# A change to a kernel

A Trainium2 kernel in Tile. Each change is traced through the code before it is run; then its result is given, and at the end why.

## The inputs

From the reference program:

~~~python
D_MODEL = 1024
BATCH = 1
SEQ = 1024
DEPTH = 1
DEC_BATCH = 8
DEC_SEQ = 1
PAST_LEN = 4096
PAGE_SIZE = 128
GDN_HEADS = 8
GDN_DK = 128
GDN_DV = 128
GDN_CONV = 4
GDN_CHUNK = 64
GDN_QK = GDN_HEADS * GDN_DK
GDN_V = GDN_HEADS * GDN_DV
GDN_CONV_CH = 2 * GDN_QK + GDN_V
SWA_Q_HEADS = 16
SWA_KV_HEADS = 4
SWA_GROUP = SWA_Q_HEADS // SWA_KV_HEADS
SWA_HD = 64
SWA_Q = SWA_Q_HEADS * SWA_HD
SWA_KV = SWA_KV_HEADS * SWA_HD
WINDOW = 128
D_FF = 2816
FFN_CONV = 3
IN_WIDTHS = (GDN_CONV_CH, GDN_V, GDN_HEADS, GDN_HEADS, SWA_Q, SWA_KV, SWA_KV, D_MODEL, D_MODEL)
IN_WIDTH = GDN_CONV_CH + GDN_V + 2 * GDN_HEADS + SWA_Q + 2 * SWA_KV + 2 * D_MODEL
EPS = 1e-6
kernel_name = "hybrid_gdn_swa_convffn_adaln_step"
_drawn_inputs = setup_inputs
def setup_inputs(seed: int = 0) -> dict:
    key = jax.random.key(seed)
    ks = jax.random.split(key, 32)
    f32 = jnp.float32
    D = D_MODEL
    def nrm(k, shape, s=1.0):
        return jax.random.normal(k, shape, f32) * s
    dt = jnp.exp(jax.random.uniform(ks[12], (DEPTH, GDN_HEADS), f32, math.log(1e-3), math.log(1e-1)))
    return {
        'x_prompt': nrm(ks[0], (BATCH, SEQ, D)),
        'x_sample': nrm(ks[1], (DEC_BATCH, DEC_SEQ, D)),
        'c_prompt': nrm(ks[2], (BATCH, D)),
        'c_sample': nrm(ks[3], (DEC_BATCH, D)),
        'state_gdn_S': nrm(ks[4], (DEPTH, DEC_BATCH, GDN_HEADS, GDN_DK, GDN_DV), 0.1),
        'state_gdn_conv': nrm(ks[5], (DEPTH, DEC_BATCH, GDN_CONV - 1, GDN_CONV_CH)),
        'cache_swa_k': nrm(ks[6], (DEPTH, DEC_BATCH, WINDOW, SWA_KV_HEADS, SWA_HD)),
        'cache_swa_v': nrm(ks[7], (DEPTH, DEC_BATCH, WINDOW, SWA_KV_HEADS, SWA_HD)),
        'state_ffn_conv': nrm(ks[8], (DEPTH, DEC_BATCH, FFN_CONV - 1, D_FF)),
        'w_mod': nrm(ks[9], (DEPTH, D, 6 * D), 0.5 * D ** -0.5),
        'b_mod': nrm(ks[10], (DEPTH, 6 * D), 0.02),
        'norm1_w': 1.0 + nrm(ks[11], (DEPTH, D), 0.05),
        'norm2_w': 1.0 + nrm(ks[13], (DEPTH, D), 0.05),
        'w_in': nrm(ks[14], (DEPTH, D, IN_WIDTH), D ** -0.5),
        'gdn_conv_w': nrm(ks[15], (DEPTH, GDN_CONV, GDN_CONV_CH), GDN_CONV ** -0.5),
        'gdn_a_log': jnp.log(jax.random.uniform(ks[16], (DEPTH, GDN_HEADS), f32, 1.0, 16.0)),
        'gdn_dt_bias': dt + jnp.log(-jnp.expm1(-dt)),
        'gdn_onorm_w': 1.0 + nrm(ks[17], (DEPTH, GDN_DV), 0.05),
        'w_gdn_out': nrm(ks[18], (DEPTH, GDN_V, D), GDN_V ** -0.5),
        'swa_sinks': nrm(ks[19], (DEPTH, SWA_Q_HEADS)),
        'w_swa_out': nrm(ks[20], (DEPTH, SWA_Q, D), SWA_Q ** -0.5),
        'w_o': nrm(ks[21], (DEPTH, D, D), D ** -0.5),
        'w_ffn_gate': nrm(ks[22], (DEPTH, D, D_FF), D ** -0.5),
        'w_ffn_up': nrm(ks[23], (DEPTH, D, D_FF), D ** -0.5),
        'ffn_conv_w': nrm(ks[24], (DEPTH, FFN_CONV, D_FF), FFN_CONV ** -0.5),
        'ffn_conv_b': nrm(ks[25], (DEPTH, D_FF), 0.02),
        'w_ffn_down': nrm(ks[26], (DEPTH, D_FF, D), D_FF ** -0.5),
        'final_norm_w': 1.0 + nrm(ks[27], (D,), 0.05),
    }
def setup_inputs(seed=0):
    import zlib
    import numpy as np
    out = dict(_drawn_inputs(seed))
    spreads = {}
    factors = {'gdn_onorm_w': 8.0, 'swa_sinks': 8.0, 'ffn_conv_b': 8.0}
    for name, (base, spread) in spreads.items():
        noise = np.random.default_rng([zlib.crc32(name.encode()), seed]).standard_normal(out[name].shape)
        drawn = base * np.exp(spread * noise) if base else spread * noise
        out[name] = __import__('jax').numpy.asarray(drawn.astype(out[name].dtype))
    for name, factor in factors.items():
        out[name] = (out[name] * factor).astype(out[name].dtype)
    return out
~~~

## The kernel

This version passes the check below. Parts that the changes do not touch are left out, as marked.

~~~python
from contextlib import ExitStack, nullcontext
from itertools import chain, islice
import concourse.bass as bass
import concourse.tile as tile
from concourse import mybir
from concourse.masks import make_identity
from concourse._compat import with_exitstack
F32 = mybir.dt.float32
F32R = mybir.dt.float32r
U32 = mybir.dt.uint32
AF = mybir.ActivationFunctionType
ALU = mybir.AluOpType
AX = mybir.AxisListType
PSUM = bass.MemoryType.PSUM
DRAM = bass.MemoryType.DRAM
P = 128
NP = 1024
NS = 8
NT = NP + NS
KC = 8
H = 8
NCH = 8
# ... lines 23 to 32 left out
KEPT = {"ident", "ones", "mhalf", "phalf", "vecs", "fcw", "mT", "a2"}
# ... lines 34 to 51 left out
class Step:
    def __init__(self, ctx, tc, I, O):
        self.ctx, self.tc, self.nc, self.I, self.O = ctx, tc, tc.nc, I, O
# ... lines 55 to 63 left out
        self.n, self.bufs = 0, {}
        self.lo_engine = None
        self.filler, self.ahead, self.fill_psum = iter(()), False, self.pmf
        self.steps, self.at, self.every = [], 0, 1
    def pool(self, name, bufs, space=None, ctx=None, side=None):
# ... lines 69 to 74 left out
    def t(self, pool, shape, tag, dt=F32, bufs=None):
        self.n += 1
        bufs = self.bufs.setdefault((id(pool), tag), bufs)
        kw = {} if bufs is None else {"bufs": bufs}
        return pool.tile(shape, dt, tag=tag, name=f"{tag}_{self.n}", **kw)
# ... lines 80 to 98 left out
                                fill=0.0, base=0, channel_multiplier=1)
        self.mhalf = self.const([P, 1], "mhalf")
        nc.gpsimd.memset(self.mhalf, -0.5)
        self.phalf = self.const([P, 1], "phalf")
        nc.gpsimd.memset(self.phalf, 0.5)
    def power(self, out, in_, expo):
        e = expo[:in_.shape[0], :]
        self.nc.gpsimd.tensor_tensor(out, in_, e.broadcast_to(list(in_.shape)), op=ALU.pow)
    def split(self, hi, lo, x, eng=None):
        self.nc.scalar.activation(hi, x, AF.Copy)
        (eng or self.nc.vector).tensor_tensor(lo, x, hi.bitcast(F32), op=ALU.subtract)
    def load_split(self, pool, shape, src, tags, bufs, raws, home=None, raw=None):
        raw = self.t(*raw[:1], shape, raw[1], bufs=raw[2]) if raw else self.t(pool, shape, "raw", bufs=raws)
        self.w_load = self.nc.sync.dma_start(raw, src)
        hi, lo = (self.t(home or pool, shape, tag, F32R, bufs=None if home else bufs) for tag in tags)
        self.split(hi, lo, raw, self.lo_engine)
        return hi, lo
    def load_w(self, src, width=P, where=None, tags=("wh", "wl"), home=None, raw=None):
        pool, bufs, raws = where or self.where
        return self.load_split(pool, [P, KC, width], src.rearrange("(k p) c -> p k c", p=P), tags, bufs, raws, home, raw)
    def win(self, col, width=P, where=None, **kw):
        return self.load_w(self.I["w_in"][0][:, col:col + width], width, where, **kw)
    def project(self, *args, **kw):
        for _ in self.project_steps(*args, **kw):
            pass
    def project_steps(self, w, X, evac, parts=(0, 1, 2), psum=None, cols=PARTS):
        whi, wlo = w
        for t in parts:
            n = cols[t][1]
            ps = self.t(psum or self.next_mm(), [P, 512], "mm")[:, :n]
            xh, xl = X[t]
            for k in range(KC):
                with self.spaced():
                    self.mm3(ps, whi[:, k, :], wlo[:, k, :], xh[:, k, :], xl[:, k, :], k == 0, k == KC - 1)
                if k < KC - 1:
                    yield
            evac(t, ps)
            yield
    def spaced(self):
        if not self.steps:
            return nullcontext()
        self.at += 1
        i = min(self.at // self.every, len(self.steps))
        return self.tc.issue_after(self.steps[i - 1]) if i else nullcontext()
    def next_mm(self):
        self.turn = (self.turn + 1) % len(self.mm)
        return self.mm[self.turn]
    def mm3(self, ps, whi, wlo, xhi, xlo, first, last, **kw):
        mm = self.nc.tensor.matmul
        mm(ps, whi, xhi, start=first, stop=False, **kw)
        mm(ps, whi, xlo, start=False, stop=False, **kw)
        self.last_mm = mm(ps, wlo, xhi, start=False, stop=last, **kw).ins
    def new_parts(self):
        return [(self.t(self.b1, [P, KC, n], f"b1h{t}", F32R), self.t(self.b1, [P, KC, n], f"b1l{t}", F32R))
                for t, (_, n) in enumerate(PARTS)]
    def transpose(self, out, in_):
        p = in_.shape[0]
        self.nc.tensor.transpose(out, in_, self.ident[:p, :p])
    def vectors(self, pool, psum):
        nc, I = self.nc, self.I
        rows = self.t(pool, [P, 2, P], "pc")
        nc.vector.memset(rows, 0.0)
        nc.scalar.dma_start(rows[0:48, 0, :], I["b_mod"][0].rearrange("(n p) -> n p", p=P))
        nc.scalar.dma_start(rows[48:56, 0, :], I["norm1_w"][0].rearrange("(n p) -> n p", p=P))
        nc.scalar.dma_start(rows[56:64, 0, :], I["norm2_w"][0].rearrange("(n p) -> n p", p=P))
        nc.scalar.dma_start(rows[64:65, 0, :], I["gdn_onorm_w"])
        nc.scalar.dma_start(rows[0:96, 1, :], I["gdn_conv_w"][0].rearrange("j (n p) -> (j n) p", p=P))
        rows2 = self.t(pool, [P, P], "pp")
        nc.sync.dma_start(rows2[0:66, :], I["ffn_conv_w"][0].rearrange("j (n p) -> (j n) p", p=P))
        nc.sync.dma_start(rows2[66:88, :], I["ffn_conv_b"][0].rearrange("(n p) -> n p", p=P))
        ps = self.t(psum, [P, 512], "pt")
        self.transpose(ps[:, 0:65], rows[0:65, 0, :])
        self.transpose(ps[:, 128:224], rows[0:96, 1, :])
        self.transpose(ps[:, 256:344], rows2[0:88, :])
        self.vecs = self.const([P, 65], "vecs")
        nc.vector.tensor_copy(self.vecs, ps[:, 0:65])
        self.bmod, self.n1w, self.n2w = self.vecs[:, 0:48], self.vecs[:, 48:56], self.vecs[:, 56:64]
        self.onw = self.const([P, 1], "onw")
        nc.vector.tensor_scalar_mul(self.onw, self.vecs[:, 64:65], 0.5)
        self.cw = self.const([P, 4, 24], "cw")
        nc.vector.tensor_copy(self.cw, ps[:, 128:224].rearrange("p (j n) -> p j n", j=4))
        self.fcw = self.const([P, 4, FT], "fcw")
        nc.vector.tensor_scalar_mul(self.fcw, ps[:, 256:344].rearrange("p (j n) -> p j n", j=4), 0.5)
    def conditioning(self, pool, psum):
        nc, I = self.nc, self.I
        c = self.t(pool, [9, NP], "qst", bufs=8)
        nc.sync.dma_start(c[0:8, :], I["c_sample"])
        nc.sync.dma_start(c[8:9, :], I["c_prompt"])
        th = self.t(pool, [9, NP], "qst", bufs=8)
        nc.scalar.activation(th, c, AF.Tanh, scale=0.5)
        s2 = self.t(pool, [9, NP], "qst", bufs=8)
        nc.vector.scalar_tensor_tensor(s2, th, 1.0, c, op0=ALU.add, op1=ALU.mult)
        ps = self.t(psum, [P, KC, 9], "pt")
        for k in range(KC):
            self.transpose(ps[:, k, :], s2[:, k * P:(k + 1) * P])
        self.cT = self.t(pool, [P, KC, 32], "cTr", bufs=1)
        nc.gpsimd.memset(self.cT, 0.0)
        nc.vector.tensor_scalar_mul(self.cT[:, :, 0:9], ps, 0.5)
        self.strips = self.t(pool, [P, 9], "strips", bufs=1)
        nc.gpsimd.memset(self.strips, 0.0)
        for j in range(4):
            r = slice(32 * j, 32 * j + 32)
            nc.gpsimd.tensor_copy(self.strips[r], self.ident[r, 32 * j:32 * j + 9])
        self.mT = self.const([P, 48, 9], "mT")
    def late_modulation(self):
        for lo in range(16, 48, 4):
            pool, tags, rtag = self.mod_where
            self.modulation(pool, self.pmf, "mm", lo, tags, rtag)
            yield
    def modulation(self, pool, psum, ptag, lo, tags, rtag):
        nc = self.nc
        ps = self.t(psum, [P, 512], ptag)
        w = self.I["w_mod"][0][:, lo * P:(lo + 4) * P].rearrange("(k p) c -> p k c", p=P)
        for k0 in range(0, KC, 4):
            ws = []
            for k in (k0, k0 + 2):
                tag, bufs = tags[k // 2 % len(tags)]
                ws.append(self.t(pool, [P, 2, 512], tag, bufs=bufs))
                self.mod_load = nc.sync.dma_start(ws[-1], w[:, k:k + 2, :])
            for j in range(4):
                nc.tensor.matmul(ps[32 * j:32 * j + 32], self.cT[:, k0 + j, :], ws[j // 2][:, j % 2, :],
                                 start=k0 == 0, stop=k0 > 0)
        rows = self.t(pool, [P, 512], rtag)
        nc.vector.tensor_copy(rows, ps)
        ps = self.t(psum, [P, 4, 9], ptag)
        for i in range(4):
            nc.tensor.matmul(ps[:, i, :], rows[:, i * P:(i + 1) * P], self.strips, start=True, stop=True)
        nc.vector.tensor_tensor(self.mT[:, lo:lo + 4, :], ps, bc(self.bmod[:, lo:lo + 4], 2, 9), op=ALU.add)
    def norm_scale(self, out, sc, w):
        n = out.shape[1]
        self.nc.vector.scalar_tensor_tensor(out, self.mT[:, sc:sc + n, :], 1.0, bc(w, 2, 9), op0=ALU.add, op1=ALU.mult)
    def token_load(self, pool, src, p, tag):
        x = self.t(pool, [P, NP], tag, bufs={"qst": 8, "raw": 2}.get(tag))
        self.x_load = self.nc.sync.dma_start(x[:p, :], src)
        return x, p
    def token_norm(self, pool, x, p):
        nc, sq = self.nc, self.junk
        ss = self.t(pool, [P, 2], "ss", bufs=3)
        nc.scalar.activation(sq[:p, :], x[:p, :], AF.Square, accum_out=ss[:p, 0:1])
        nc.vector.tensor_scalar(ss[:p, 0:1], ss[:p, 0:1], 1.0 / NP, EPS, op0=ALU.mult, op1=ALU.add)
        self.power(ss[:p, 1:2], ss[:p, 0:1], self.mhalf)
        nc.vector.tensor_scalar_mul(x[:p, :], x[:p, :], ss[:p, 1:2])
        return x
    def load_rows(self, pool, t, tags):
        lo, n = PARTS[t]
        xs = [self.token_load(pool, self.I["x_prompt"][0][lo + c:lo + c + P, :], P, tag)
              for c, tag in zip(range(0, n // P * P, P), tags)]
        if n % P:
            xs.append(self.token_load(pool, self.I["x_sample"].rearrange("b s d -> (b s) d"), NS, tags[-1]))
# ... lines 248 to 250 left out
    def modulate_part(self, pool, psum, t, xs, a, sh, ks=range(KC)):
# ... lines 252 to 256 left out
        if n % P and ks[0] == 0:
            ps = self.t(psum, [P, KC, NS], "pt")
# ... lines 259 to 264 left out
        for k in ks:
            ps = self.t(psum, [P, 512], ("pt", "pv")[k % 2])[:, :np_]
            for c in range(np_ // P):
                self.transpose(ps[:, c * P:(c + 1) * P], xs[c][:, k * P:(k + 1) * P])
            v = self.t(pool, [P, 512], ("pp", "pc")[k % 2], bufs=2)[:, :np_]
# ... lines 270 to 274 left out
    def decays(self, pool, psum):
        nc, I = self.nc, self.I
        pool_, bufs, raws = self.where
# ... lines 278 to 281 left out
        ch = self.t(pool, [32, NT], "vch")
        for t, (lo, n) in enumerate(PARTS):
# ... lines 284 to 288 left out
            nc.scalar.copy(ch[:, lo:lo + n], ps)
        raw2 = self.t(self.pmf, [P, 9, 32], "mm")
        for c in range(9):
            m = P if c < 8 else NS
            self.transpose(raw2[:m, c, :], ch[:, c * P:c * P + m])
        small = carver(self.t(pool, [P, 512], "new", bufs=1), self.t(pool, [P, 64], "dc1", bufs=1))
# ... lines 295 to 299 left out
        with self.tc.issue_after(self.w_load.ins):
# ... lines 301 to 331 left out
        ps = self.t(self.pmf, [P, 512], "mm")
# ... lines 333 to 346 left out
        rows = self.t(pool, [64, 256], "ko", bufs=1)
        nc.vector.tensor_copy(rows, ps2)
        self.drow = self.t(self.dr, [64, 2, P], "drow")
        nc.sync.dma_start(self.drow.rearrange("r a i -> r (a i)"), rows)
# ... lines 351 to 358 left out
    def attention(self, pool, psum):
        nc, I = self.nc, self.I
# ... lines 361 to 363 left out
        with self.tc.issue_after(self.x_load.ins):
# ... lines 365 to 368 left out
        V = self.t(pool, [P, NCH, 256], "V", bufs=1)
# ... lines 370 to 378 left out
        v_out, v_end = self.value_pair(pool, psum, 0, V, vx)
# ... lines 380 to 386 left out
        keys, queries = {0: k0}, {0: q0 + q1}
        self.xrows = self.turn_rows(pool)
        next(self.xrows)
        for g in range(4):
            self.attention_group(pool, psum, g, queries[g], *keys[g // 2][g % 2], V, sink)
            if g < 3:
                self.fill_psum = self.pmm
                for step in ("VQ", "QDFKC", "QHHH")[g]:
                    if step == "V":
                        self.attention_values(pool, psum, 1, V, vx)
                        nc.sync.dma_start(self.O[8][0, 0].rearrange("w g d -> w (g d)"), V[:, 7, :])
                    elif step == "Q":
                        queries[g + 1] = self.attention_queries(pool, 2 * g + 2, 2 * g + 3)
                    elif step == "K":
                        keys[1] = self.attention_keys(pool, 1, kx)
# ... lines 402 to 405 left out
                    elif step == "H":
                        self.later(lambda: next(self.first), 50)
                    else:
                        for _ in range(24):
                            self.later(lambda: next(self.filler), 100)
# ... lines 411 to 421 left out
    def first_head(self, pool):
        self.kqv0 = self.t(self.dr, [3, P, NP], "kqv0")
        for i, (tile_, tag) in enumerate(((8, "wmh"), (0, "wml"), (16, "vch"))):
# ... lines 425 to 428 left out
    def attention_values(self, pool, psum, i, V, vx):
        w = self.win(COL_SV + i * P)
        out, end = self.value_pair(pool, psum, i, V, vx)
        self.project(w, self.h, out)
        end()
    def value_pair(self, pool, psum, i, V, vx):
# ... lines 435 to 438 left out
        def v_end():
            nc.gpsimd.tensor_copy(vx[:, i, :], vch[:, NP:])
            for c0 in (0, 4):
                tp = self.t(psum, [P, 4, P], "pt")
                for c in range(4):
                    self.transpose(tp[:, c, :], vch[:, (c0 + c) * P:(c0 + c + 1) * P])
                nc.vector.tensor_copy(V[:, c0:c0 + 4, i * P:(i + 1) * P], tp)
        return v_out, v_end
    def key_pair(self, pool, i, kx):
# ... lines 448 to 450 left out
        def k_out(t, ps):
            lo, n = PARTS[t]
            np_ = min(n, NP - lo)
            for s in range(2):
                a, b = slice(s * 64, s * 64 + 64), slice(64 - s * 64, 128 - s * 64)
# ... lines 456 to 464 left out
    def attention_keys(self, pool, i, kx):
        keys, k_out = self.key_pair(pool, i, kx)
        self.project(self.win(COL_SK + i * P), self.h, k_out)
        return keys
    def query_pair(self, pool, qt):
        nc = self.nc
        Qp = [self.t(pool, [P, NP], "qst", F32R, bufs=8) for _ in range(2)]
        def q_out(t, ps):
            lo, n = PARTS[t]
            np_ = min(n, NP - lo)
            for r in range(2):
                a, b = slice(r * 64, r * 64 + 64), slice(64 - r * 64, 128 - r * 64)
# ... lines 477 to 483 left out
    def attention_queries(self, pool, *tiles):
        Q = []
# ... lines 486 to 490 left out
    def attention_group(self, pool, psum, g, Q, KH, KL, V, sink):
        nc = self.nc
        for n0 in (0, 4):
            ob = self.t(pool, [P, 2, 512], "obt", bufs=2)
            if 2 * g + n0 // 4 == 6:
                with self.tc.issue_after(self.x_load.ins):
                    self.later(self.sample_keys, 0)
                    self.later(lambda: self.sample_softmax(pool, psum), 0)
            for n in range(n0, n0 + 4):
                self.attention_block(pool, psum, g, n, Q, KH, KL, V, sink[:, 4 * g:4 * g + 4], ob)
                if g == 0 and n < 4:
                    for _ in range(3 if n == 3 else 2):
                        with self.tc.issue_after(self.scored.ins):
                            self.later(lambda: next(self.xrows), 50)
                if g == 3:
                    self.fill_psum = self.pmm
                    for _ in range(2 if n < 6 else 18):
                        with self.tc.issue_after(self.scored.ins):
                            self.later(lambda: next(self.filler), 120)
            for j in range(2):
                nc.sync.dma_start(self.ob[2 * g + j][:, n0 * P:(n0 + 4) * P], ob[:, j])
            for _ in range((2, 1, 1, 1, 2, 1, 0, 0)[2 * g + n0 // 4]):
                with self.tc.issue_after(self.x_load.ins):
                    self.later(lambda: next(self.mods), 100)
    def attention_block(self, pool, psum, g, n, Q, KH, KL, V, sink, ob):
        nc = self.nc
        E = self.t(pool, [P, 4, P], "E", bufs=3)
        lo = max(0, n - 1) * P
        w = (n + 1) * P - lo
        if n == 0:
            nc.gpsimd.memset(E, NEG)
        for half in range(2):
            sc = self.t(psum, [P, 2, 256], "sc", bufs=2)
            for r in range(2):
                q = Q[2 * half + r][:, n * P:(n + 1) * P]
                self.scored = nc.tensor.matmul(sc[:, r, 256 - w:256], q, KH[:, lo:lo + w], start=True, stop=False)
                nc.tensor.matmul(sc[:, r, 256 - w:256], q, KL[:, lo:lo + w], start=False, stop=True)
            Eh = E[:, 2 * half:2 * half + 2, :]
            if n:
                nc.scalar.activation(Eh, sc[:, :, 0:P], AF.Copy)
            nc.vector.copy_predicated(Eh, bc(self.trilu, 1, 2), sc[:, :, P:256])
        m = self.t(pool, [P, 4], "m", bufs=3)
        nc.vector.tensor_reduce(m, E, axis=AX.X, op=ALU.max)
        nc.vector.tensor_tensor(m, m, sink, op=ALU.max)
        es = self.t(pool, [P, 4], "es", bufs=3)
        nc.vector.tensor_tensor(es, sink, m, op=ALU.subtract)
        nc.scalar.activation(es, es, AF.Exp)
        nc.vector.tensor_scalar_mul(m, m, -1.0)
        den = self.t(pool, [P, 4], "den", bufs=3)
        for r in range(4):
            nc.scalar.activation(E[:, r, :], E[:, r, :], AF.Exp, bias=m[:, r:r + 1], accum_out=den[:, r:r + 1])
        nc.vector.tensor_tensor(den, den, es, op=ALU.add)
        nc.vector.reciprocal(den, den)
        for r in range(4):
            if r < 2:
                nc.scalar.activation(E[:, r, :], E[:, r, :], AF.Copy, scale=den[:, r:r + 1])
            else:
                nc.vector.tensor_scalar_mul(E[:, r, :], E[:, r, :], den[:, r:r + 1])
        pt = self.t(psum, [P, 4, P], "pt", bufs=2)
        for r in range(4):
            self.transpose(pt[:, r, :], E[:, r, :])
        pc = self.t(pool, [P, 4, P], "pc", bufs=2)
        nc.vector.tensor_tensor(pc, pt, bc(self.triu, 1, 4), op=ALU.mult)
        pp = None
        if n:
            pp = self.t(pool, [P, 4, P], "pp", bufs=2)
            nc.vector.tensor_tensor(pp, pt, bc(self.stril, 1, 4), op=ALU.mult)
        pv = self.t(psum, [P, 2, P], "pv", bufs=1)
        ch = slice(g * 64, g * 64 + 64)
        for back, ps in ((0, pc), (1, pp))[:1 + (n > 0)]:
            for r in range(2):
                nc.tensor.matmul(pv[64 * r:64 * r + 64], V[:, n - back, ch], ps[:, r::2, :],
                                 start=back == 0, stop=back == (n > 0))
        nc.scalar.copy(ob[:, :, n % 4 * P:(n % 4 + 1) * P], pv)
    def sample_cache(self, pool, psum, kx, vx):
        nc, I = self.nc, self.I
        tp = self.t(self.pmf, [NS, 4, P], "mm")
        for i in range(2):
            self.transpose(tp[:, i, :], kx[:, i, P:136])
            self.transpose(tp[:, 2 + i, :], vx[:, i, :])
        new = self.t(pool, [NS, 512], "new", bufs=1)
        nc.vector.tensor_copy(new, tp.rearrange("b i c -> b (i c)"))
        newd = self.t(self.dr, [1, 2, NS, 256], "newd")
        for c in range(2):
            nc.sync.dma_start(newd[0, c], new[:, c * 256:(c + 1) * 256])
        kv = []
        for c, (cache, out) in enumerate(((I["cache_swa_k"], self.O[7]), (I["cache_swa_v"], self.O[9]))):
            halves = []
            for b in (0, 4):
                kc = self.t(pool, [P, 4, 256], "qst")
                nc.sync.dma_start(kc, cache[0][b:b + 4].rearrange("b w g d -> w b (g d)"))
                nc.sync.dma_start(kc[0:1], newd[:, c, b:b + 4])
                halves.append(kc)
            kv.append(halves)
            old = lambda a, w: a[0][:, w:w + 127].rearrange("b w g d -> b (w g d)").rearrange("b (s e) -> s b e", s=16)
            with self.tc.issue_after(self.w_load.ins):
                nc.sync.dma_start(old(out, 0), old(cache, 1))
            nc.sync.dma_start(out[0][:, 127].rearrange("b g d -> b (g d)"), newd[0, c])
        qa = self.t(pool, [P, 2, 2, 160], "qa", bufs=1)
        nc.gpsimd.memset(qa, 0.0)
        spread = qa.rearrange("k p h (i c) -> k p h i c", c=40)
        queries = self.qs.rearrange("d (p a q) (h i) -> d p a q h i", p=2, a=2, h=2)
        for a, c, p in ((a, c, p) for a in range(2) for c in range(2) for p in range(2)):
            nc.vector.tensor_copy(spread[64 * a:64 * a + 64, p, :, :, 4 * a + c:4 * a + 4:2].rearrange("d h i q -> d q h i"),
                                  queries[64 * c:64 * c + 64, p, a])
        self.samples = kv, qa
    def sample_keys(self):
        kc = self.samples[0][0]
        for half in kc:
            for p in range(2):
                tp = self.t(self.pmf, [P, 4, P], "mm")
                for b in range(4):
                    self.transpose(tp[:, b, :], half[:, b, p * P:(p + 1) * P])
                self.nc.scalar.copy(half[:, :, p * P:(p + 1) * P], tp)
    def sample_product(self, out, wide, halves):
        for i in range(4):
            for j in range(4):
                self.nc.tensor.matmul(out[32 * j:32 * j + 32], wide[:, j // 2, j % 2, 32 * i:32 * i + 32],
                                      halves[j % 2][:, i, j // 2 * P:(j // 2 + 1) * P], start=i == 0, stop=i == 3)
    def sample_softmax(self, pool, psum):
        nc, I = self.nc, self.I
        (kc, vc), qa = self.samples
        ps = self.t(self.pmf, [P, P], "mm")
        self.sample_product(ps, qa, kc)
        sk = self.t(pool, [P, 8], "sk", bufs=1)
        sinkc = self.t(pool, [P, 1], "sinkc", bufs=1)
        for p in range(2):
            src = I["swa_sinks"][0][p * 8:p * 8 + 8].rearrange("(r o) -> r o", o=1)
            nc.sync.dma_start(sinkc[p * 64:p * 64 + 64, :], src.unsqueeze(0).broadcast_to([NS, 8, 1]))
        nc.vector.tensor_reduce(sk[:, 0:1], ps, axis=AX.X, op=ALU.max)
        nc.vector.tensor_tensor(sk[:, 0:1], sk[:, 0:1], sinkc, op=ALU.max)
        nc.vector.tensor_tensor(sk[:, 1:2], sinkc, sk[:, 0:1], op=ALU.subtract)
        nc.scalar.activation(sk[:, 2:3], sk[:, 1:2], AF.Exp)
        nc.vector.tensor_scalar_mul(sk[:, 3:4], sk[:, 0:1], -1.0)
        pr = self.t(pool, [P, P], "pr", bufs=1)
        nc.scalar.activation(pr, ps, AF.Exp, bias=sk[:, 3:4], accum_out=sk[:, 4:5])
        nc.vector.tensor_tensor(sk[:, 5:6], sk[:, 4:5], sk[:, 2:3], op=ALU.add)
        nc.vector.reciprocal(sk[:, 6:7], sk[:, 5:6])
        nc.vector.tensor_scalar_mul(pr, pr, sk[:, 6:7])
        ps = self.t(self.pmf, [P, P], "mm")
# ... lines 631 to 633 left out
        ps = self.t(self.pmf, [P, P], "mm")
        self.sample_product(ps, qa, vc)
        nc.vector.tensor_copy(pr, ps)
        pv = self.t(self.pmf, [P, 2, NS, 8], "mm")
        self.transpose(pv.rearrange("d p b r -> d (p b r)"), pr)
        obs = self.t(pool, [P, 8, NS], "obs", bufs=1)
        outs = obs.rearrange("d (p a q) b -> d p a q b", p=2, a=2)
        for a, c in ((a, c) for a in range(2) for c in range(2)):
            nc.vector.tensor_copy(outs[64 * c:64 * c + 64, :, a],
                                  pv[64 * a:64 * a + 64, :, :, 4 * a + c:4 * a + 4:2].rearrange("d p b q -> d p q b"))
        nc.sync.dma_start(self.ob[:, :, NP:NT].rearrange("i p b -> p i b"), obs)
    def delta_setup(self):
# ... lines 646 to 651 left out
        for g in range(2):
            r = slice(64 * g, 64 * g + 64)
# ... lines 654 to 657 left out
        for b in range(4):
            r = slice(32 * b, 32 * b + 32)
# ... lines 660 to 664 left out
        for w in self.wd:
            with self.tc.issue_after(self.x_load.ins):
# ... lines 667 to 687 left out
    def delta_project(self, pa, pool, h):
        K = self.t(pool, [P, NCH, P], "K", bufs=3)
        Q = self.t(pool, [P, NCH, P], "Q", bufs=3)
        V = self.t(pool, [P, NCH, P], "v0", bufs=1)
        for i, (tile_, out) in enumerate(((8 + h, K), (h, Q), (16 + h, V))):
# ... lines 693 to 697 left out
        self.kqv[h] = K, Q, V
# ... lines 699 to 704 left out
    def pieces(self, n):
        for _ in range(n):
            for _ in range(8):
                next(self.filler, None)
            yield
    def turn_rows(self, pool):
        nc, I = self.nc, self.I
# ... lines 712 to 721 left out
        for i, c in enumerate(chunks):
# ... lines 723 to 745 left out
    def delta_prepare(self, pool, psum, h):
        nc = self.nc
        K, Q, V = self.kqv[h]
        G = self.t(pool, [P, NCH, P], "G", bufs=1)
        rows = self.drow[h * NCH:(h + 1) * NCH]
        nc.sync.dma_start(G, rows[:, 0, :].unsqueeze(0).broadcast_to([P, NCH, P]))
# ... lines 752 to 789 left out
        for c0 in (0, 4):
            tp = self.t(psum, [P, 4, P], "tp", bufs=2)
            for c in range(4):
                self.transpose(tp[:, c, :], V[:, c0 + c, :])
            nc.vector.tensor_tensor(vn[:, c0:c0 + 4, :], tp, bc(nk[:, c0:c0 + 4], 2, P), op=ALU.mult)
            yield
        for c in (0, 4):
            e = self.t(pool, [P, 4, P], "ed", bufs=1)
            nc.sync.dma_start(e, rows[c:c + 4, 1, :].unsqueeze(0).broadcast_to([P, 4, P]))
            nc.vector.tensor_tensor(Q[:, c:c + 4, :], Q[:, c:c + 4, :], e, op=ALU.mult)
        self.prep = U, kd, A, vn, n2, c1
    def delta_scan(self, pool, psum, h, prep):
# ... lines 802 to 804 left out
        S = None
        self.steps, self.at, self.every = [], 0, 2
        def step(ins):
            if h + 2 >= H:
                self.steps.append(ins.ins)
# ... lines 810 to 859 left out
    def unit_inverse(self, pool, psum, h, U):
        nc, W = self.nc, self.W
        ud = self.t(self.dr, [NCH, 4, 32, 32], "ud", bufs=2)
        blocks = [slice(32 * b, 32 * b + 32) for b in range(4)]
        pairs = [(blocks[0], blocks[1]), (blocks[2], blocks[3])]
        for b, r in enumerate(blocks):
            nc.sync.dma_start(ud[:, b].rearrange("n j i -> j n i"), U[r, :, r])
        MR = self.t(pool, [P, 16, 16], "MR", bufs=1)
        for p in range(4):
            c = slice(16 * (p % 2), 16 * (p % 2) + 16)
# ... lines 870 to 889 left out
        for p in range(4):
            q, c = 16 * (p % 2) + 8 * (p // 2), slice(16 * (p % 2), 16 * (p % 2) + 16)
            nc.sync.dma_start(wd[:, :, q:q + 8, c].rearrange("n b q i -> (n b) q i"), T[blocks[p]])
        W32 = self.t(pool, [P, NCH, 32], "T", bufs=1)
        for b, r in enumerate(blocks):
# ... lines 895 to 938 left out
    def conv_states(self, pool, psum):
        nc, I = self.nc, self.I
        self.gsp = self.const([P, 24, NS], "gsp")
        with self.tc.issue_after(self.w_load.ins):
            nc.sync.dma_start(self.O[5][0][:, 0:2, :], I["state_gdn_conv"][0][:, 1:3, :])
        for c0 in range(0, 24, 8):
            rows = self.t(pool, [24, NP], "vch")
            nc.sync.dma_start(rows, I["state_gdn_conv"][0].rearrange("b j c -> (b j) c")[:, c0 * P:(c0 + 8) * P])
            tp = self.t(self.pmf, [P, 8, 24], "mm")
            for c in range(8):
                self.transpose(tp[:, c, :], rows[:, c * P:(c + 1) * P])
# ... lines 950 to 956 left out
    def last_rows(self):
# ... lines 958 to 961 left out
        for n, (c, m) in enumerate(((72, 96), (168, 96), (0, 72))):
# ... lines 963 to 975 left out
    def sample_delta(self, pool2):
        nc, I = self.nc, self.I
# ... lines 978 to 997 left out
        ps = self.t(self.psm, [P, 1], "mm")
# ... lines 999 to 1017 left out
        rows = small(2, P, r=1)
        nc.gpsimd.memset(rows, 0.0)
        for i in range(2):
# ... lines 1021 to 1025 left out
            for h in range(4):
                at = slice(32 * h, 32 * h + 2 * NS)
                (nc.scalar.copy if h % 2 else nc.vector.tensor_copy)(rows[at, i, :], ps[at])
            yield
        pks = self.t(self.psm, [P, 2 * P], "mm")
        for i in range(2):
            self.transpose(pks[:, i * P:(i + 1) * P], rows[:, i, :])
# ... lines 1033 to 1040 left out
        ps = self.t(self.psm, [H * NS, P], "mm")
# ... lines 1042 to 1051 left out
        ps = self.t(self.psm, [H * NS, 1], "mm")
# ... lines 1053 to 1095 left out
        self.nc.scalar.activation(th, ps, AF.Tanh, scale=0.5)
        self.nc.vector.tensor_scalar(out, th, 0.5, 0.5, op0=ALU.mult, op1=ALU.add)
    def weave(self, *streams):
        tc = self.tc
        p = end = tc.cur_priority
        for gen, start, step in streams:
            at = tc.cur_priority = p + start
            for _ in gen:
                if step == 1:
                    end = max(end, tc.cur_priority)
                at += step
                tc.cur_priority = max(at, tc.cur_priority) if step == 1 else at
# ... lines 1108 to 1116 left out
    def gates(self):
        nc = self.nc
        self.sgb, self.sga = self.t(self.dr, [8, P, NT], "sgb"), self.t(self.dr, [8, P, NT], "sga")
        tiles = [(col + j * P, dst[j]) for col, dst in ((COL_GB, self.sgb), (COL_GA, self.sga)) for j in range(8)]
        load = lambda i: self.win(tiles[i][0], where=self.fill_where[i % len(self.fill_where)])
        ahead = None
        for i, (col, dst) in enumerate(tiles):
# ... lines 1124 to 1135 left out
    def early_out(self):
# ... lines 1137 to 1143 left out
        for i, j in enumerate(EARLY_ORDER):
# ... lines 1145 to 1159 left out
    def branches(self, pool, pool2):
        nc, I = self.nc, self.I
        first = self.part_rooms(pool2, 0)
        ob = {**self.obX, 1: self.load_part(pool2, self.ob, 1)}
        ub = [self.t(pool, [P, KC, n], f"t{t}", bufs=1) for t, (_, n) in enumerate(PARTS)]
        samples, rows = self.sample_delta(pool2), self.last_rows()
# ... lines 1166 to 1168 left out
        def ya_out(t, ps):
# ... lines 1170 to 1173 left out
            for q, (lo, m) in enumerate(QUARTERS):
# ... lines 1175 to 1180 left out
        for j, t in (*late[:2], *((j, t) for j in range(7) for t in (0, 1) if t or (j, t) in late[2:]), (7, 1), *late[-1:] * (7 not in EARLY)):
            with self.tc.issue_after(self.last_mm), self.tc.issue_after(self.w_load.ins):
                next(samples, None)
                if j > 3:
                    next(rows, None)
# ... lines 1186 to 1188 left out
            if t and j in (3, 4):
                with self.tc.issue_after(self.w_load.ins):
# ... lines 1191 to 1202 left out
        self.mix = [tuple(self.t(self.bm, [P, KC, QW], f"bm{x}{q}", F32R)[:, :, :n] for x in "hl")
                    for q, (_, n) in enumerate(QUARTERS)]
# ... lines 1205 to 1257 left out
    def output_weights(self, j):
# ... lines 1259 to 1266 left out
        for c in (0, 512) if j == 0 else (slice(None),):
            c = c if j else slice(c, c + 512)
# ... lines 1269 to 1274 left out
    def add_gated(self, t, ps, j, m, by=None):
# ... lines 1276 to 1286 left out
    def second_norm(self, pool, psum, t):
# ... lines 1288 to 1299 left out
        for c in range(nc_):
            w = min(P, n - c * P)
            for i, sq in enumerate(sqs):
                at = nc.tensor.matmul(ss[:w, c:c + 1], sq[:, c * P:c * P + w], self.ones[:, 0:1], start=i == 0,
                                      stop=i == len(sqs) - 1)
        self.norm_at = [at]
# ... lines 1306 to 1355 left out
    def ffn_states(self, pool, psum):
        nc, I = self.nc, self.I
        fcw = self.fcw
        with self.tc.issue_after(self.w_load.ins):
# ... lines 1360 to 1362 left out
        rows = raw[:88, :4 * P].rearrange("q (n p) -> q n p", n=4)
        flat = I["state_ffn_conv"][0].rearrange("b j (c p) -> (b j c) p", p=P)
        nc.sync.dma_start(rows, flat.rearrange("(n q) p -> q n p", q=88))
        tp = self.t(psum, [P, 4, 88], "wv", bufs=2)
        for n in range(4):
            self.transpose(tp[:, n, :], rows[:, n, :])
        st = tp.rearrange("p n q -> p (n q)").rearrange("p (b j c) -> p b j c", b=NS, j=2)
        tmp = raw[:, 4 * P:4 * P + NS * FT].rearrange("p (b c) -> p b c", b=NS)
        nc.vector.tensor_tensor(sp, st[:, :, 0, :], bc(fcw[:, 0, :], 1, NS), op=ALU.mult)
        nc.vector.tensor_tensor(tmp, st[:, :, 1, :], bc(fcw[:, 1, :], 1, NS), op=ALU.mult)
        nc.vector.tensor_tensor(sp, sp, tmp, op=ALU.add)
        yield
        nc.vector.tensor_tensor(sp, sp, bc(fcw[:, 3, :], 1, NS), op=ALU.add)
# ... lines 1376 to 1398 left out
    def pair_product(self, psum, w, pairs, evac, after={}):
        nc = self.nc
        bank = lambda pl, tag, n: self.t(pl, [P, 512], tag, bufs=2)[:, :n]
        width = [QUARTERS[2 * p][1] for p in range(2)]
        x, v, y, r = {}, {}, {}, {}
        def product(ps, p, i, first=True):
            (wh, wl), (xh, xl) = w[i], self.X[p][i]
            kw = {} if first else {"skip_group_check": True}
            with self.tc.issue_after(after[i].ins) if i in after else nullcontext():
# ... lines 1408 to 1437 left out
    def ffn_gate_up(self, pool, pool2, psum, f, w, first):
        nc, I = self.nc, self.I
        fcw = self.fcw
# ... lines 1441 to 1455 left out
        def conv(p, i):
# ... lines 1457 to 1459 left out
            col = lambda j: fcw[:, j, f + i:f + i + 1]
# ... lines 1461 to 1491 left out
        sums = self.sums[:, 5 * p:5 * p + 5, :n]
# ... lines 1493 to 1500 left out
    def ffn_down(self, pool, psum):
        nc, I = self.nc, self.I
# ... lines 1503 to 1514 left out
        def fetch(s):
# ... lines 1516 to 1520 left out
            at, *src = made[i]
# ... lines 1522 to 1528 left out
            nc.sync.dma_start(raw[:, :n], self.xd[at, g])
            loaded[s] = raw
        def part(s):
            room = self.room(tags[s % len(tags)], [P, KC * QW])
            hi, lo = room[:, :n + 512], room[:, n + 512:2 * (n + 512)]
            with ExitStack() as after:
                for ins in (self.last_up, self.last_copy) if 5 <= s < len(tags) else (self.took,) if s >= len(tags) and self.took else ():
                    after.enter_context(self.tc.issue_after(ins.ins))
# ... lines 1537 to 1545 left out
        def step(s, ps, p, j, first, last, kw):
            hi, lo = ready[s]
            x, w = slice(256 * p, 256 * p + 256 + 4 * p), slice(n + j * P, n + j * P + P)
# ... lines 1549 to 1551 left out
        def take(ps, i, p, j):
# ... lines 1553 to 1555 left out
            for k, h in enumerate(home[i]):
# ... lines 1557 to 1570 left out
        for c in chains[:-1]:
            ps = {(p, j): self.t(pl, [P, 512], tag, bufs=k)[:, :256 + 4 * p] for (p, j), (pl, tag, k) in zip(order, banks)}
            for i in c:
                for g in range(G):
                    fetch_to(s + len(tags), i != c[-1] or g < G - 6)
                    for p, j in order:
                        step(s, ps[p, j], p, j, g == 0 and i == c[0], g == G - 1, {"skip_group_check": True} if i != c[0] else {})
# ... lines 1578 to 1590 left out
        for k, (p, j) in enumerate((p, j) for p in (1, 0) for j in range(4)):
# ... lines 1592 to 1598 left out
            for _ in range({5: 6, 6: 1}.get(k, 0)):
                next(tail)
        for _ in tail:
            pass
    def ffn_rows(self, pool, psum):
# ... lines 1604 to 1607 left out
        for n, (c, m) in enumerate(((44, 88), (132, 88), (0, 44))):
# ... lines 1609 to 1614 left out
    def norm_rows(self, pool, psum, chunks):
        nc, I = self.nc, self.I
# ... lines 1617 to 1621 left out
        tiles, ys = [], [self.t(self.pw, [P, NP], "raw", bufs=3)[:w] for _ in chunks]
        squares = {3: (0, 0), 6: (4, 1), 7: (7, 2)} if m > 1 else {3: (0, 0), 7: (4, 1)}
        for j in range(8):
# ... lines 1625 to 1628 left out
            if j in squares:
                a, i = squares[j]
                for n, ps in enumerate(tiles[-1]):
# ... lines 1632 to 1646 left out
        for n, (c, y) in enumerate(zip(chunks, ys)):
            r = ss[:, 4, n:n + 1]
            dst = self.O[0][0][c:c + P, :] if c < NP else self.O[1].rearrange("b s d -> (b s) d")
            for q in (0, 1):
                s = slice(512 * q, 512 * q + 512)
# ... lines 1652 to 1663 left out
        nc, S = self.nc, ExitStack
# ... lines 1665 to 1673 left out
                with S() as left:
                    xl = self.pool("xl", 1, ctx=left)
                    self.x1 = [self.t(pl, [P, KC, n], "x1") for pl, (_, n) in zip((xl, xr), HALF)]
                    self.x1d = self.t(self.dr, [KC, P, NT], "x1d")
                    self.squares, self.X, self.wo = {}, {}, []
                    norm = lambda q: self.second_norm(xr, psum, q)
                    self.weave((chain(*(self.output_pass(xr, q) for q in range(4))), 0, 1),
                               (self.ffn_states(xr, psum), 460, 30),
                               (chain(norm(0), self.operands(xr, 0, 0)), 250, 10),
                               (chain(norm(1), self.operands(xr, 0, 1)), 490, 20),
                               (chain(norm(2), self.operands(xr, 1, 0)), 730, 120))
                with S() as left:
                    pool = self.pool("pf", 1, ctx=left)
                    w = self.pair_weights(pool, self.I["w_ffn_gate"][0], 0)
                    last, ops = norm(3), self.operands(xr, 1, 1)
                    self.weave((chain(islice(last, 3), islice(ops, 1), last, ops), -100, 1))
                    right.close()
                    xp = self.pool("xj", 1, ctx=c, side="right")
                    xj = [self.t(xp, [P, NT], f"x1_{j}") for j in range(2)]
                    with S() as right2:
                        pool2 = self.pool("pa", 1, ctx=right2, side="right")
                        self.copies = self.t(self.bm, [P, KC, QW], "bml3", F32R).bitcast(F32)
                        self.sums = self.t(pool2, [P, 10, QW], "r")
                        for f in range(0, FT, 2):
                            if f == 2:
                                for j in range(2):
                                    nc.sync.dma_start(xj[j], self.x1d[j])
                            self.ffn_gate_up(pool, pool2, psum, f,
                                             w if f == 0 else self.pair_weights(pool, self.I["w_ffn_gate"][0], f), f == 0)
            pool = self.pool("pd", 1, ctx=c)
            x1 = {j: self.t(pool, [P, NT], f"x1_{j}") for j in (5, 6, 7)}
            self.x1 = xj + [x1.get(j) for j in range(2, 8)]
            self.fw = None
            self.ffn_down(pool, psum)
    def run(self):
        S, nc = ExitStack, self.nc
        self.constants()
        with S() as ca:
            with S() as c:
                pool, psum = self.pool("p2", 1, ctx=c), self.pool("q2", 1, PSUM, ctx=c)
                for tag, bufs in dict(qst=8, raw=2, kh=2, kl=2, E=3, obt=2, pp=2, pc=2, o=2).items():
                    self.bufs[id(pool), tag] = bufs
                self.conditioning(pool, psum)
                self.vectors(pool, psum)
                self.h = self.new_parts()
                self.a1 = self.const([P, KC, 9], "a1")
                for lo in (8, 0, 12, 4):
                    self.modulation(pool, psum, "sc", lo, (("qst", 8),), "mrows")
                    if lo == 8:
                        self.junk = self.t(pool, [P, NP], "vch", bufs=1)
                        xs = self.norm_part(pool, self.load_rows(pool, 0, ("raw", "raw", "V")))
                    if lo in (8, 12):
                        k = lo - 8
                        self.norm_scale(self.a1[:, k:k + 4, :], lo, self.n1w[:, k:k + 4])
                    if lo == 0:
                        self.modulate_part(pool, psum, 0, xs, self.a1, 0, range(4))
                    if lo == 12:
                        self.early = [self.win(COL_SK)]
                    if lo == 4:
                        self.early.append(self.win(COL_SQ))
                with self.tc.issue_after(self.mod_load.ins):
                    self.early.append(self.win(COL_SV, tags=("wmh", "wml"), home=pool, raw=(pool, "qst", 8)))
                with self.tc.issue_after(self.w_load.ins):
                    self.xs = {1: self.load_rows(pool, 1, ["qst"] * 3)}
                self.junk = self.t(pool, [P, NP], "qst", bufs=8)
                self.early.append(self.win(COL_SQ + P, tags=("obt", "obt"), home=pool))
                self.xs[2] = self.load_rows(pool, 2, ("raw", "raw", "V"))
                self.modulate_part(pool, psum, 0, xs, self.a1, 0, range(4, KC))
                self.attention(pool, psum)
            cg = S()
            pgt = self.pool("pgt", 1, ctx=cg)
            self.pz, self.zs = self.pool("pz", 1, ctx=cg), True
            pg = self.pool("pg", 1, ctx=ca)
            self.fill_side = pg, 1, 1
            self.fill_where, self.gt = [self.fill_side], (pgt, "gt")
            with S() as c:
                pa, pool, psum = self.pool("pa", 1, ctx=c), self.pool("p4", 1, ctx=c), self.pool("q4", 1, PSUM, ctx=c)
                self.W = self.t(pool, [P, NCH, P], "W", bufs=1)
                nc.gpsimd.memset(self.W, 0.0)
                self.kqv, self.sg = {}, {}
                self.weave((self.delta_project(pa, pool, 0), 0, 1))
                self.weave((self.delta_prepare(pool, psum, 0), 0, 1), (self.delta_project(pa, pool, 1), 100, 1))
                for h in range(H):
                    if h + 2 == H:
                        self.fill_where, self.fill_psum = [self.fill_side, self.where], None
                        self.mm = [self.pmm, self.pmm, self.pmf]
                    prep = self.prep
                    streams = [(self.unit_inverse(pool, psum, h, prep[0]), 0, 1),
                               (self.delta_scan(pool, psum, h, prep), 100, 1)]
                    if h + 2 < H:
                        streams[1:1] = [(chain(self.pieces(2), self.head_projections(pa, pool, h)), 100000, 100)]
                        streams.append((self.pieces(3), 10000, 100))
                    else:
                        if h + 2 == H:
                            streams[1:1] = [(chain(self.pieces(3), *(self.delta_gate(pa, pool, i) for i in (h, h + 1))), 100000, 100)]
                        streams.append((self.head_projections(pa, pool, h), 100000, 100))
                    if h + 1 < H:
                        streams.append((self.delta_prepare(pool, psum, h + 1), 250, 1))
                    self.weave(*streams)
                    self.steps = []
                for _ in self.filler:
                    pass
            self.a2 = self.const([P, KC, 9], "a2")
            self.norm_scale(self.a2, 32, self.n2w)
        with S() as c:
            pool2, pool = self.pool("p6b", 1, ctx=c), self.pool("p6", 1, ctx=c)
            self.psm, more = self.pool("qs", 2, PSUM, ctx=c), self.pool("qb", 2, PSUM, ctx=c)
            mm, self.mm, self.turn = self.mm, [self.pmm, self.pmm, self.pmf, more, more], -1
            self.branches(pool, pool2)
            self.mm = mm
        cg.close()
        self.wctx.close()
        self.second_half()
@with_exitstack
def body(ctx, tc, I, O):
    Step(ctx, tc, I, O).run()
_INS = ['x_prompt', 'x_sample', 'c_prompt', 'c_sample', 'state_gdn_S', 'state_gdn_conv', 'cache_swa_k',
        'cache_swa_v', 'state_ffn_conv', 'w_mod', 'b_mod', 'norm1_w', 'norm2_w', 'w_in', 'gdn_conv_w',
        'gdn_a_log', 'gdn_dt_bias', 'gdn_onorm_w', 'w_gdn_out', 'swa_sinks', 'w_swa_out', 'w_o',
        'w_ffn_gate', 'w_ffn_up', 'ffn_conv_w', 'ffn_conv_b', 'w_ffn_down', 'final_norm_w']
_OUTS = [((1, 1024, 1024), 'float32'), ((8, 1, 1024), 'float32'),
         ((1, 1, 8, 128, 128), 'float32'), ((1, 8, 8, 128, 128), 'float32'),
         ((1, 1, 3, 3072), 'float32'), ((1, 8, 3, 3072), 'float32'),
         ((1, 1, 128, 4, 64), 'float32'), ((1, 8, 128, 4, 64), 'float32'),
         ((1, 1, 128, 4, 64), 'float32'), ((1, 8, 128, 4, 64), 'float32'),
         ((1, 1, 2, 2816), 'float32'), ((1, 8, 2, 2816), 'float32')]
def kernel(**inputs):
    import numpy as _np
    import concourse.bacc as _bacc
    import concourse.tile as _tile
    from concourse import mybir as _mybir
    from concourse.bass_utils import run_bass_kernel_spmd as _run
    nc = _bacc.Bacc("TRN2", target_bir_lowering=False, num_devices=1)
    arrays, ins, outs = {}, {}, []
    for name in _INS:
        a = _np.ascontiguousarray(inputs[name])
        arrays[f"in_{name}_dram"] = a
        ins[name] = nc.dram_tensor(f"in_{name}_dram", a.shape, _mybir.dt.from_np(a.dtype), kind="ExternalInput").ap()
    for i, (shape, dtype) in enumerate(_OUTS):
        dt = _mybir.dt.from_np(_np.dtype(dtype))
        outs.append(nc.dram_tensor(f"out_{i}_dram", shape, dt, kind="ExternalOutput").ap())
    with _tile.TileContext(nc, schedule_with_timeline_sim=True) as tc:
        body(tc, ins, outs)
    r = _run(nc, [arrays], core_ids=[0])
    return tuple(r.results[0][f"out_{i}_dram"] for i in range(len(_OUTS)))
~~~

## The check

Each version is built for the chip and then run in the instruction-level simulator with its race detector on. The run must end, and the outputs must be finite and agree with the reference within bounds. A version can fail by a data race, a semaphore race, a deadlock, NaN or inf, wrong values, a read of memory that it has not written, or a refusal by the build. The simulator fills memory that was never written with NaN and refuses most reads of bytes that still belong to an earlier tile. Tile gives a tile its slot at its first write; tiles of one tag take their slots in the order in which the code first writes them, while other ready work may be reordered; a deadlock over slots is found when the kernel is built.

## Change 1, to the kernel above

~~~diff
--- before.py
+++ after.py
@@ -557,10 +557,13 @@
             nc.vector.tensor_tensor(pp, pt, bc(self.stril, 1, 4), op=ALU.mult)
         pv = self.t(psum, [P, 2, P], "pv", bufs=1)
         ch = slice(g * 64, g * 64 + 64)
-        for back, ps in ((0, pc), (1, pp))[:1 + (n > 0)]:
+        top, bottom, whole = slice(0, 64), slice(64, P), slice(0, P)
+        products = [(0, pc, whole, bottom), (0, pc, top, top), (1, pp, bottom, bottom), (1, pp, whole, top)]
+        products = products[:4 if n else 2]
+        for i, (back, ps, keys, at) in enumerate(products):
             for r in range(2):
-                nc.tensor.matmul(pv[64 * r:64 * r + 64], V[:, n - back, ch], ps[:, r::2, :],
-                                 start=back == 0, stop=back == (n > 0))
+                nc.tensor.matmul(pv[64 * r:64 * r + 64, :, at], V[keys, n - back, ch], ps[keys, r::2, at],
+                                 start=i == 0, stop=i == len(products) - 1, skip_group_check=True)
         nc.scalar.copy(ob[:, :, n % 4 * P:(n % 4 + 1) * P], pv)
     def sample_cache(self, pool, psum, kx, vx):
         nc, I = self.nc, self.I
~~~

### Trace

1. The diff has one hunk, the value product in `attention_block`. The loop over `(0, pc), (1, pp)` becomes four products (two at n = 0), each with a key range `keys` and a query range `at`. It touches the PSUM tile `pv` ([P, 2, P] fp32, tag "pv", 1024 bytes a partition, one bank), partition slices of `V`, `pc` and `pp`, the `start`/`stop` flags, and adds `skip_group_check=True`. No tile or tag is added.

2. Layout. `self.transpose(pt[:, r, :], E[:, r, :])` puts keys on partitions and queries on the free axis. `copy_predicated` with `trilu` places the current chunk's scores in `E` where key ≤ query, so `pc` (times `triu`) holds the current chunk at key ≤ query, and `pp` (times `stril`) holds the previous chunk at key > query. The mask constructors are left out. The reading is taken from the names and from the 128-wide window folded into one square.

3. Is a nonzero quarter dropped? For `pc`, queries 64–127 use keys 0–127 (product 0) and queries 0–63 use keys 0–63 (product 1). The dropped quarter, keys 64–127 against queries 0–63, has key > query, where `pc` is zero. For `pp`, queries 64–127 use keys 64–127 (product 2) and queries 0–63 use all keys (product 3). The dropped quarter has key < query, where `pp` is zero. The sums are complete.

4. Shapes. The output is [64, 2, 64], the stationary operand [K, 64] and the moving operand [K, 2, 64], with K = 128, 64, 64, 128. Both inputs share `keys`, so they start on the same partition, 0 or 64. The output starts at partition 0 or 64, a legal column tile. The trailing step is 1. All bytes that these products read of `V`, `pc` and `pp` were written before, and `pp` is `None` only at n = 0, where `products[:2]` drops it.

5. Written-bits. The Trainium skill, "PSUM — Partial Sum Buffer", states that a first matmul clears the bits over the whole bank on the quadrants it writes, and that a later matmul overwrites where the bit is clear and adds where it is set. For r = 0 (quadrants 0, 1), product 0 with `start=i == 0` clears the bank and writes columns 64–127 and 192–255. Product 1 finds columns 0–63 and 128–191 clear and overwrites. Product 2 adds on the first set, product 3 on the second. r = 1 does the same on quadrants 2, 3, and its clear leaves quadrants 0, 1 alone. The groups use disjoint columns, which is the idiom that page allows.

6. Trips. At n = 0, products 0 and 1 cover all 256 columns on both partition halves, so `nc.scalar.copy(ob[...], pv)` reads only written bytes. At n = 3 and n = 7, `V[keys, n - 1, ch]` is chunk 2 and chunk 6, in range. Each block begins with a fresh clear, so the reused slot leaves nothing stale.

7. Neighbours on TensorE for n > 0, as (rows, output partitions, columns):
   - i=1, r=0: rows 0–63, partitions 0–63, top columns
   - i=1, r=1: rows 0–63, partitions 64–127, top columns
   - i=2, r=0: rows 64–127, partitions 0–63, bottom columns
   - i=2, r=1: rows 64–127, partitions 64–127, bottom columns

   Products 1 and 2 are 64×64 tiles of one tiling mode on different row groups, issued back to back.

8. Can they write the bank together? The Trainium skill, "TensorE: Matmul & The Clock Gate", says matmuls start and end in program order, but matmuls on distinct row groups run concurrently, starting about 4 ns apart. Order therefore does not separate them. Tile (0,0) from i=1, r=0 and tile (64,0) from i=2, r=0 both write quadrants 0, 1 of the `pv` bank. Tiles (0,64) and (64,64) both write quadrants 2, 3. The Trainium skill, "PSUM — Partial Sum Buffer", says different row tiles may not access one bank at the same time, that software has to synchronise them, and that disjoint columns do not avoid a collision.

9. Does anything order them? Tile gives two TensorE instructions queue order only, which falls short across row tiles. Their output columns are disjoint, and no wait or full-array matmul stands between product 1 and product 2 in the printed list. `skip_group_check` concerns the accumulation group only. The old loop used K = 128 throughout, so no pair of row tiles existed. The pair is open from g = 0, n = 1 onward.

10. Remaining places. The copy out of `pv` depends on all its writers through Tile, and the next block's first write waits for the single slot's release, as the tag and `bufs=1` are unchanged. No new cycle over slots arises.

11. Weighing. Arithmetic, bits, coverage and operands close in steps 3 to 6. The one open fault is the unsynchronised pair of row tiles writing one bank and quadrant, present in the instruction stream of every block with n > 0. The forecast is a PSUM bank conflict reported as a race at block n = 1 of group 0.

Verdict before the run: it fails with a data race (chance of passing: 22 in 100).

### Result

The version failed with a data race.

~~~text
PsumBankConflict: PSUM bank conflict (core 0): PE WRITE(pv_184_1075) and the earlier PE WRITE(pv_184_1075) both use PSUM bank 5, partitions 0-31, and nothing orders them: the earlier instruction is PE instruction #538 and engine PE is only synchronized with PE instructions through #526. PSUM collision: two Tensor Engine matmuls from different row tiles (stationary operands at SBUF partitions 0 and 64, tiling mode 64x64) write the same PSUM bank quadrant (partitions 0-63 and 0-63) without ordering. The PE array runs different row tiles of one tiling mode concurrently; on trn2 this is NRT error 1004 (PSUM_COLLISION) at 4 or more fp32 columns per matmul and silently wrong sums at 1-2 columns.
Prior Instruction I-1078 :  PE Matmult out=[dt.float32@pv_184_1075_set:[[256, 64], [128, 2], [1, 64]]] in=[dt.float32@pc_182_1071_set:[[512, 64], [256, 2], [1, 64]], dt.float32@V_87_386_set+256:[[2048, 64], [1, 64]]] start_tensor_calc=False stop_tensor_calc=False tile_size=(64, 64) tile_position=(0, 0) 
Current Instruction I-1080 :  PE Matmult wait:S[DVE_49]>=139 out=[dt.float32@pv_184_1075_set+64:[[256, 64], [128, 2], [1, 64]]] in=[dt.float32@pp_183_1073_set+32832:[[512, 64], [256, 2], [1, 64]], dt.float32@V_87_386_set+131072:[[2048, 64], [1, 64]]] start_tensor_calc=False stop_tensor_calc=False tile_size=(64, 64) tile_position=(64, 0) 
~~~

## Trying a fix

Steps 7 to 9 found this fault: I-1078 is product 1 at r=0 on row tile (0, 0), I-1080 product 2 at r=0 on (64, 0), both writing `pv` partitions 0-63 in bank 5. A repair must remove one row tile; giving product 2 all keys adds only `stril` zeros.

~~~diff
--- before.py
+++ after.py
@@ -559,5 +559,5 @@
         ch = slice(g * 64, g * 64 + 64)
         top, bottom, whole = slice(0, 64), slice(64, P), slice(0, P)
-        products = [(0, pc, whole, bottom), (0, pc, top, top), (1, pp, bottom, bottom), (1, pp, whole, top)]
+        products = [(0, pc, whole, bottom), (0, pc, top, top), (1, pp, whole, bottom), (1, pp, whole, top)]
         products = products[:4 if n else 2]
         for i, (back, ps, keys, at) in enumerate(products):
~~~

No matmul of `pv` starts at row 64 any more: product 1 is the only one on 64 rows, and its tiles start at row 0, so two row tiles of one mode no longer meet in the bank. Product 2 reads whole written operands and adds zeros. The remaining risk is the passage from 64 rows back to 128; the passage from product 0 to product 1 raised no report. Written-bits and query columns stay as traced, so a pass is likely. Chance of passing: 90 in 100.

The patched version passed the check.

The run confirms that no reported conflict is left and that the outputs agree; the patched version was not run on a chip. The patch cures the fault: no `pv` matmul starts at row 64. It gives up the quarter that the change dropped from `pp`; the one dropped from `pc` stays. "A repair must remove one row tile" is too strong: a semaphore wait between the two tiles could also order them. That only `stril` zeros are added rests on left-out mask lines.

## Why change 1 failed

The rule is the one cited in step 8, as the message narrows it: different row tiles of one tiling mode may not write the same PSUM bank quadrant at once, and software must order them. Queue order is too little. Each matmul writes 2 × 64 = 128 fp32 columns, so an overlap on a chip would raise error 1004 (not run on a chip). Before the change every product of `pv` spanned all 128 rows, and the two `r` halves were column tiles on different quadrants, so no pair of row tiles existed.

The trace in hindsight. Steps 7 to 9 decided it and hold. The wait that I-1080 carries counts a VectorE semaphore and does not order the pair: by the message PE is synchronized only through #526, and the earlier matmul is #538. The block is n = 1 of group 0, as step 11 forecast: the `V` operand of `pp` is chunk 0, channels from 0, and that of `pc` is at `+256`, chunk 1. Steps 2 and 3 rested on the left-out mask constructors. The passing run bears out the quarter dropped from `pc` and the written-bits of step 5, with product 2 on all keys. The quarter dropped from `pp` stays untested, since the patched version computes it again. The second pair, (0,64) with (64,64), was not reported and is absent from the patched version.

To carry over. When a change slices a matmul's contraction so that operands start at different partitions, list the tile positions of neighbouring matmuls. Check whether two row tiles of one tiling mode write the same PSUM bank and quadrant with only queue order between them; disjoint columns do not help.
